# A change to a kernel

A Trainium2 kernel in raw Bass. Each change is traced through the code before it is run; then its result is given, and at the end why.

## The inputs

From the reference program:

~~~python
D_MODEL = 1024
BATCH = 1
SEQ = 512
DEPTH = 2
HEAD_DIM = 64
N_HEADS = D_MODEL // HEAD_DIM
A_GROUPS = ((128, 1), (512, 4), (2048, 16))
A_HEADS_PER_GROUP = N_HEADS // 4
A_HEADS = A_HEADS_PER_GROUP * len(A_GROUPS)
B_HEADS = N_HEADS - A_HEADS
GRID_W = 64
NA_ROWS_MAX = 8
NA_COLS = 16
NA_QCOLS = 16
T5_BUCKETS = 32
T5_MAX_DIST = 1024
CONV_WIDTH = 31
N_EXPERTS = 16
N_GROUPS = 4
TOP_K = 2
D_EXPERT = 512
ALPHA = (2 * DEPTH) ** 0.25
BETA = (8 * DEPTH) ** -0.25
LN_EPS = 1e-5
NEG = -1e30
kernel_name = "hybrid_dilated_natten_conformer_moe_encoder"
_drawn_inputs = setup_inputs
def setup_inputs(seed: int = 0) -> dict:
    key = jax.random.key(seed)
    ks = jax.random.split(key, 24)
    f32 = jnp.float32
    d = D_MODEL
    n_even = (DEPTH + 1) // 2
    n_odd = DEPTH // 2
    def nrm(k, shape, scale):
        return jax.random.normal(k, shape, f32) * scale
    return {
        'x': nrm(ks[0], (BATCH, SEQ, d), 1.0),
        'w_in_attn': nrm(ks[1], (n_even, d, 3 * d), d ** -0.5),
        'w_out_attn': nrm(ks[2], (n_even, d, d), d ** -0.5 * BETA),
        'rel_bias': nrm(ks[3], (T5_BUCKETS, A_HEADS), 0.2),
        'rpb_2d': nrm(ks[4], (n_even, B_HEADS, 2 * NA_ROWS_MAX - 1, 2 * NA_COLS - 1), 0.2),
        'w_pw1': nrm(ks[5], (n_odd, d, 2 * d), d ** -0.5),
        'b_pw1': nrm(ks[6], (n_odd, 2 * d), 0.02),
        'w_dw': nrm(ks[7], (n_odd, CONV_WIDTH, d), CONV_WIDTH ** -0.5),
        'b_dw': nrm(ks[8], (n_odd, d), 0.02),
        'conv_ln_g': 1.0 + nrm(ks[9], (n_odd, d), 0.05),
        'conv_ln_b': nrm(ks[10], (n_odd, d), 0.02),
        'w_pw2': nrm(ks[11], (n_odd, d, d), d ** -0.5 * BETA),
        'b_pw2': nrm(ks[12], (n_odd, d), 0.02),
        'ln_mix_g': 1.0 + nrm(ks[13], (DEPTH, d), 0.05),
        'ln_mix_b': nrm(ks[14], (DEPTH, d), 0.02),
        'ln_ffn_g': 1.0 + nrm(ks[15], (DEPTH, d), 0.05),
        'ln_ffn_b': nrm(ks[16], (DEPTH, d), 0.02),
        'w_router': nrm(ks[17], (d, N_EXPERTS), d ** -0.5),
        'router_bias': nrm(ks[18], (N_EXPERTS,), 0.01),
        'w_gate': nrm(ks[19], (DEPTH, N_EXPERTS, d, D_EXPERT), d ** -0.5),
        'w_up': nrm(ks[20], (DEPTH, N_EXPERTS, d, D_EXPERT), d ** -0.5),
        'w_down': nrm(ks[21], (DEPTH, N_EXPERTS, D_EXPERT, d), D_EXPERT ** -0.5 * BETA),
    }
def setup_inputs(seed=0):
    import zlib
    import numpy as np
    out = dict(_drawn_inputs(seed))
    spreads = {}
    factors = {'rel_bias': 3.398,
     'rpb_2d': 3.16,
     'b_pw1': 8.0,
     'b_dw': 3.338,
     'conv_ln_b': 3.807,
     'b_pw2': 3.007,
     'conv_ln_g': 2.758}
    for name, (base, spread) in spreads.items():
        noise = np.random.default_rng([zlib.crc32(name.encode()), seed]).standard_normal(out[name].shape)
        drawn = base * np.exp(spread * noise) if base else spread * noise
        out[name] = __import__('jax').numpy.asarray(drawn.astype(out[name].dtype))
    for name, factor in factors.items():
        out[name] = (out[name] * factor).astype(out[name].dtype)
    return out
~~~

## The kernel

This version passes the check below. Parts that the changes do not touch are left out, as marked.

~~~python
import math
from contextlib import ExitStack
import numpy as np
import concourse.bass as bass
from concourse import mybir
F32 = mybir.dt.float32
BF16 = mybir.dt.bfloat16
I32 = mybir.dt.int32
ALU = mybir.AluOpType
ACT = mybir.ActivationFunctionType
X_AXIS = mybir.AxisListType.X
P = 128
D = 1024
SEQ = 512
NT = SEQ // P
KD = D // P
HD = 64
GRID_W = 64
NE = 16
NG = 4
EPG = NE // NG
DE = 512
# ... lines 23 to 29 stand in the diff
SCALE = HD ** -0.5
SLOTS = 6
CH = 4096
NOVER = SEQ * 2 // P - 1
# ... lines 34 to 88 left out
def trunk(nc, x, w_in_attn, w_out_attn, rel_bias, rpb_2d, w_pw1, b_pw1, w_dw, b_dw, conv_ln_g,
# ... lines 90 to 92 left out
    with ctx:
        def sb(name, shape, dt=F32):
            return ctx.enter_context(nc.sbuf_tensor(name, shape, dt))
# ... lines 96 to 98 left out
        x_tok = sb("x_tok", [P, NT, D])
        x_feat = sb("x_feat", [P, KD, SEQ])
        K4 = 1024
        arena = sb("arena", [P, 73 * 256])
        def at(kib, n):
            return arena[:, kib * 256:kib * 256 + n]
# ... lines 105 to 109 left out
        bias = at(48, (4 * NB0 + 8) * P)
# ... lines 111 to 123 left out
        ln_g = at(16, D)
        ln_b = at(20, D)
        xg = at(24, 2 * D).rearrange("p (b n) -> p b n", b=2)
        xgT = at(32, 2 * D).rearrange("p (b k n) -> p b k n", b=2, k=KD)
        y_sb = at(40, 2 * D).rearrange("p (b n) -> p b n", b=2)
        hid = at(48, DE)
        sig = at(50, DE)
        hidT = at(52, DE).rearrange("p (k n) -> p k n", k=KE)
# ... lines 132 to 145 stand in the diff
        cvec = at(42, 64)
        crow = at(43, 1024)
        vrow = at(47, P)
        odd_taps = at(48, 512)
        bpw2 = at(52, D)
        ident = sb("ident", [P, P])
        ones = sb("ones", [P, P])
# ... lines 153 to 155 left out
        slot_bf = sb("slot_bf", [P, P], BF16)
        small = sb("small", [P, 96])
        window = sb("window", [P, 4, NX])
        nmax = sb("nmax", [P, 64])
        psum_e = sb("psum_e", [P, 64])
        rinv = sb("rinv", [P, 64])
        wr = sb("wr", [P, KD, NE])
# ... lines 163 to 170 stand in the diff
        bias_dn = nc.dram_tensor("bias_dn", [16, 4 * HW], F32).ap()
        xs = [nc.dram_tensor(f"xs{n}", [SEQ, D], F32).ap() for n in range(2)]
        Y = [nc.dram_tensor(f"Y{n}", [2 * SEQ, D], F32).ap() for n in range(2)]
# ... lines 174 to 187 left out
        S = {n: sem(n) for n in (
            "x_in", "consts", "bucket_in", "rel_in", "rpb_in", "router_in", "preset", "bf_ready",
            "row_mm", "row_cp", "row_out", "row_rep", "rpb_out", "bias_in", "bias_n", "biases_in", "xf0_mm", "xf0_cp",
# ... lines 191 to 204 stand in the diff
               "o_y", "p_chain")
        class Layer:
            def __init__(self, l):
                self.l = l
# ... lines 209 to 213 left out
            def wait(self, eng, name, v, i=None, k=0):
                v = self.value(name, v)
                eng.wait_ge(self[name], v if i is None else i * k + v)
        L = [Layer(l) for l in range(2)]
# ... lines 218 to 235 left out
        NU = len(UNITS)
        LAG = 2
# ... lines 238 to 257 left out
        def t3(v, b):
            return v.rearrange("p (a b) -> p a b", b=b)
# ... lines 260 to 265 left out
        m0, m1, msk = small_buf(64), small_buf(64), small_buf(64)
        mtmp = small_buf(64)
        g01 = small_buf(8)
        gden = small_buf(4)
        posm = small_buf(64)
        pos_bf = small_buf(32, BF16)
        msk_bf = small_buf(32, BF16)
        meta = small_buf(2 * NT * NE, BF16)
        idx_f = small_buf(4 * NE)
        idx_a = small_buf(NE)
        idxg = small_buf(NE, I32)
        idxs = small_buf(NE, I32)
# ... lines 278 to 298 left out
        def item_views(n):
            kind, what = ITEMS[n][:2]
            bank = ps[n % 4][:, :]
# ... lines 302 to 327 left out
        def load(sp, c, src, kk=KD):
            if c >= SLOTS:
                sp.wait_ge(*reader_done(c - SLOTS))
            sp.dma_start(slot(c, kk), src).then_inc(w_full[c % SLOTS], 16)
# ... lines 332 to 335 left out
        def _(sp):
            sp.dma_start(x_tok[:, :, :], x[0].rearrange("(t p) d -> p t d", p=P)).then_inc(S["x_in"], 16)
# ... lines 338 to 341 left out
            def experts(l):
# ... lines 343 to 353 left out
                with sp.Fori(0, ROUNDS) as i:
                    for u in range(2):
                        n = 2 + u
                        for which in range(3):
                            c = base + 2 + 3 * n + which
                            if which == 2:
                                m.wait(sp, "dn_mm", 2 * (n - 2) + 2, i, 4)
                            else:
                                m.wait(sp, "gu_mm", 2 * (n - 1) + which + 1, i, 4)
# ... lines 363 to 369 left out
                m.wait(sp, "nover", 1)
                n = sp.value_load(nover_i[0:1, 0:1], min_val=0, max_val=NOVER)
                with sp.If(n > 0):
                    with sp.Fori(0, n) as j:
                        m.wait(sp, "o_idx", 1, j, 1)
                        sp.sem_inc(S["passed"], 1)
                        e = sp.value_load(over_e_i[0:1, 0:1], min_val=0, max_val=NE - 1)
                        for which in range(3):
                            if which:
                                m.wait(sp, "o_mm", which, j, 3)
                            dst = over_w.rearrange("p (k n) -> p k n", k=KE if which == 2 else KD)
                            sp.dma_start(dst, expert_w(e, which)).then_inc(m["o_w"], 16)
            experts(0)
            for c, col in enumerate((0, 1024, 512, 1536)):
                load(sp, CONV + c, pk(w_pw1[0])[:, :, col:col + 512])
# ... lines 385 to 390 stand in the diff
                return pe.matmul(out_, lhsT, rhs, start=first, stop=last)
            def to_features(t, m, mm_sem, cp_sem):
                for half in range(2):
                    n = 2 * t + half
# ... lines 395 to 399 left out
                    ins.then_inc(m[mm_sem], 1)
# ... lines 401 to 406 left out
            for n in range(NROW):
# ... lines 408 to 410 left out
                mm(ps[n % 2][0:12, 0:c1 - c0], rel_sb[:, :], bucket_sb[0:33, c0:c1]).then_inc(S["row_mm"], 1)
# ... lines 412 to 415 left out
            for n, (kind, what, c, col) in enumerate(ITEMS):
# ... lines 417 to 420 left out
                w, bank = slot(c), ps[n % 4]
# ... lines 422 to 441 left out
            def scores(u):
# ... lines 443 to 446 left out
                bank = 2 * (u % 2)
# ... lines 448 to 498 left out
            def mixer_out(l, src, c0, ready):
                m = L[l]
                def logits(t):
# ... lines 502 to 505 left out
                    ins.then_inc(m["logit_mm"], 1)
# ... lines 507 to 528 left out
            def routing(l):
                m = L[l]
                m.wait(pe, "mask", 1)
                mk = t3(msk_bf, NE)
                for t in range(NT):
                    for a in range(t):
                        mm(ps[0][:, t * NE:(t + 1) * NE], ones_bf[:, :], mk[:, a], a == 0, False)
                    mm(ps[0][:, t * NE:(t + 1) * NE], before_bf[:, :], mk[:, t], t == 0, True)
                for t in range(NT):
# ... lines 538 to 548 stand in the diff
                    par = e % 2
                    m.wait(pe, f"g_full{par}", 16 * (e // 2 + 1), i, 16)
                    if e > 0:
                        m.wait(pe, "xt_cpA", e, i, 2)
                        m.wait(pe, "xt_cpV", e, i, 2)
                    for half in range(2):
# ... lines 555 to 573 left out
                def down(e, i=None):
                    m.wait(pe, "ht_cp", e + 1, i, 2)
                    if e > 0:
                        m.wait(pe, "y_cpA", e, i, 2)
                        m.wait(pe, "y_cpV", e, i, 2)
                    c = base + (47 if e == 15 else 4 + 3 * e)
                    filled(pe, c, i)
                    for half in range(2):
# ... lines 582 to 584 left out
                        ins.then_inc(m["dn_mm"], 1)
# ... lines 586 to 607 left out
            def more_tiles(l):
                m = L[l]
                m.wait(pe, "nover", 1)
                m.wait(pe, "y_cpA", NE)
                m.wait(pe, "y_cpV", NE)
                n = pe.value_load(nover_i[0:1, 0:1], min_val=0, max_val=NOVER)
                om = ometa.rearrange("p (k t c) -> p k t c", k=2, t=NT)
                with pe.If(n > 0):
                    with pe.Fori(0, n) as j:
# ... lines 617 to 626 left out
                        for half in range(2):
                            m.wait(pe, "o_w", 16 * (half + 1), j, 48)
# ... lines 629 to 638 left out
                        for half in range(2):
                            for k in range(KE):
                                ins = mm(ps[5 + half][:, :], hidT[:, k, :],
                                         over_w.rearrange("p (k n) -> p k n", k=KE)[:, k, half * 512:(half + 1) * 512],
                                         k == 0, k == KE - 1)
# ... lines 644 to 650 stand in the diff
                for c in range(8):
                    ins = pe.transpose(ps[5][:, c * 32:c * 32 + NTAP], crow[0:NTAP, c * P:(c + 1) * P], ident[0:NTAP, 0:NTAP])
                ins.then_inc(S["cvec_mm"], 1)
                L[0].wait(pe, "xf2_cp", 2 * NT)
                def side_taps(c):
                    pe.wait_ge(S["u_ready"], c + 1)
# ... lines 657 to 666 stand in the diff
                        ch = CONV + 2 * (c // 4) + gate
                        if c % 4 == 0:
                            filled(pe, ch)
                        if c >= 2:
                            pe.wait_ge(S["u_ready"], c - 1)
                        for k in range(KD):
                            ins = mm(ps[2 * gate + c % 2][:, :], slot(ch)[:, k, (c % 4) * P:(c % 4 + 1) * P], x_feat[:, k, :],
# ... lines 674 to 678 left out
                for c in range(8):
                    pe.wait_ge(S["conv_done"], c + 1)
                    ins = mm(ps[4][:, :], ones[:, :], conv_o[:, c, :], c == 0, c == 7)
                ins.then_inc(S["csum_mm"], 1)
                for c in range(8):
                    pe.wait_ge(S["c_sq"], c + 1)
                    mm(ps[5][:, :], ones[:, :], csq[:, c % 2, :], c == 0, c == 7).then_inc(S["cvar_mm"], 1)
# ... lines 686 to 697 left out
        def _(act):
# ... lines 699 to 704 left out
            def features_copy(t, m, mm_sem, cp_sem):
                for half in range(2):
                    m.wait(act, mm_sem, 2 * t + half + 1)
                    copy(x_feat[:, 4 * half:4 * half + 4, t * P:(t + 1) * P],
                         ps[6 + half][:, :].rearrange("p (k n) -> p k n", k=4)).then_inc(m[cp_sem], 1)
# ... lines 710 to 723 left out
            act.dma_start(small[:, :], c_small).then_inc(S["consts"], 16)
# ... lines 725 to 760 left out
            for step in range(NU + LAG + 1):
                parts = parts_of(step - LAG) if LAG <= step < NU + LAG else []
                if parts:
                    part_copy(parts[0])
                if step < NU:
                    exponentials(step)
                for n in parts[1:]:
                    part_copy(n)
# ... lines 769 to 781 stand in the diff
                m.wait(act, "logit_mm", NT)
                act.activation(scores_s, ps[5][:, 0:NT * NE], ACT.Sigmoid).then_inc(m["score"], 1)
            def experts(l):
                m = L[l]
# ... lines 786 to 795 left out
                def hidden_copy(e, i=None):
                    m.wait(act, "ht_mm", e + 1, i, 2)
                    if e >= 1:
                        m.wait(act, "dn_mm", 2 * e, i, 4)
                    copy(hidT, ps[4][:, :].rearrange("p (k n) -> p k n", k=KE)).then_inc(m["ht_cp"], 1)
                def rows_out(e, i=None):
                    m.wait(act, "dn_mm", 2 * e + 1, i, 4)
# ... lines 803 to 808 stand in the diff
                hidden_copy(0)
                silu(1)
                rows_copy(2)
                rows_out(0)
# ... lines 813 to 832 left out
            def more_tiles(l):
                m = L[l]
                m.wait(act, "nover", 1)
                n = act.value_load(nover_i[0:1, 0:1], min_val=0, max_val=NOVER)
                with act.If(n > 0):
                    with act.Fori(0, n) as j:
                        m.wait(act, "o_mm", 1, j, 3)
# ... lines 840 to 851 stand in the diff
                copy(taps[:, :, 0:NTAP], ps[5][:, 0:256].rearrange("p (c n) -> p c n", c=8)[:, :, 0:NTAP])\
                    .then_inc(S["cvec_cp"], 1)
                act.wait_ge(S["act_chain"], 1)
                act.wait_ge(S["cvec_cp"], 1)
# ... lines 856 to 863 stand in the diff
                    diagonals(c)
                    act.wait_ge(S["pw1_mm"], 2 * c + 2)
                    if c >= 2:
                        act.wait_ge(S["u_ready"], c - 1)
                    act.activation(gsig[:, c % 2, :], ps[2 + c % 2][:, :], ACT.Sigmoid, bias=cvec[:, 8 + c:9 + c])\
                        .then_inc(S["gate_sig"], 1)
                for c in range(8):
                    act.wait_ge(S["c_dev"], c + 1)
                    if c >= 2:
                        act.wait_ge(S["cvar_mm"], c - 1)
                    act.activation(csq[:, c % 2, :], conv_o[:, c, :], ACT.Square).then_inc(S["c_sq"], 1)
                act.wait_ge(S["c_ve"], 1)
                act.activation(crstd, crstd, ACT.Sqrt).then_inc(S["c_std"], 1)
                for c in range(8):
                    act.wait_ge(S["c_z"], c + 1)
                    act.activation(conv_o[:, c, :], conv_o[:, c, :], ACT.Silu, bias=cvec[:, 32 + c:33 + c],
                                   scale=cvec[:, 24 + c:25 + c]).then_inc(S["c_act"], 1)
# ... lines 881 to 890 left out
        def _(dve):
            link = Chain(dve, S["dve_chain"])
            tt, ts, stt = dve.tensor_tensor, dve.tensor_scalar, dve.scalar_tensor_tensor
# ... lines 894 to 917 left out
            def logits(u):
                kind, j, t = UNITS[u]
                bank = 2 * (u % 2)
# ... lines 921 to 924 left out
                if kind == "dilated":
                    biased(lg[:, 0:512], ps[bank][:, :], bias0[:, j, (NT - 1 - t) * P:(2 * NT - 1 - t) * P], 2 * u)
                    biased(lg[:, 512:768], ps[bank + 1][:, 0:256], bias12[:, j, :], 2 * u + 1).then_inc(S["sc_read"], 1)
                    dve.wait_ge(S["sc_read"], u + 1)
                    dve.reduce_max(nmax[:, u:u + 1], mx[:, 2 * u:2 * u + 2], X_AXIS, negate=True).then_inc(S["nmax"], 1)
                else:
# ... lines 931 to 934 left out
                    tt(lg[:, 0:nk].rearrange("p (b r c) -> p b r c", r=8, c=16),
                       ps[bank][:, 0:nk].rearrange("p (b r c) -> p b r c", r=8, c=16), win, ALU.add).then_inc(S["sc_read"], 1)
                    dve.wait_ge(S["sc_read"], u + 1)
                    link(biased(lg[:, 0:nk], lg[:, 0:nk], bias_n[:, j, P * x0:P * x0 + nk], 2 * u))
                    ts(nmax[:, u:u + 1], mx[:, 2 * u:2 * u + 1], -1.0, None, ALU.mult).then_inc(S["nmax"], 1)
            def normalize(u):
                nk = P * key_blocks(u)
                dve.wait_ge(S["probs"], u + 1)
                link(dve.reciprocal(rinv[:, u:u + 1], psum_e[:, u:u + 1]))
                ts(probs[:, u % 4, 0:nk], probs[:, u % 4, 0:nk], rinv[:, u:u + 1], None, ALU.mult).then_inc(S["pnorm"], 1)
            for u in range(NU):
                logits(u)
# ... lines 947 to 961 stand in the diff
            def mixer(l):
                m = L[l]
                if l == 1:
                    dve.wait_ge(S["xres"], NT)
                else:
                    dve.wait_ge(S["res_in"], 16)
                for t in range(NT):
                    for half in range(2):
                        n = 2 * t + half
                        m.wait(dve, "mo_mm", n + 1)
                        row = x_tok[:, t, 512 * half:512 * (half + 1)]
                        if l == 0:
                            stt(row, x_res[:, t, 512 * half:512 * (half + 1)], ALPHA, ps[n % 4][:, :], ALU.mult, ALU.add).then_inc(m["mo_read"], 1)
                        else:
                            tt(row, ps[n % 4][:, :], row, ALU.add).then_inc(m["mo_read"], 1)
                    m.wait(dve, "mo_read", 2 * t + 2)
                    if t == 0:
                        m.wait(dve, "lnp_in", 32)
                    norm(t, m, "ln_ve", "ln_std", "ln_done", *((ln_g0, ln_b0) if l == 0 else (ln_g, ln_b)))
            def routing(l):
# ... lines 982 to 987 stand in the diff
                tt(q[:, :, 0:3], a[:, :, 0:3], a[:, :, 1:4], ALU.add)
                tt(q[:, :, 3:5], a[:, :, 0:2], a[:, :, 2:4], ALU.add)
                link(tt(q[:, :, 5:6], a[:, :, 0:1], a[:, :, 3:4], ALU.add))
                link(dve.reduce_max(gtop, q, X_AXIS))
                link(dve.reduce_max(gmax, t3(gtop, NG), X_AXIS))
                link(tt(t3(geq, NG), t3(gtop, NG), gmax.unsqueeze(2).broadcast_to([P, NT, NG]), ALU.is_equal))
                link(tt(t3(geq, NG), t3(geq, NG), on4(0, NG, NT), ALU.mult))
# ... lines 995 to 1003 left out
                link(tt(t3(ties, 16), t3(ties, 16), on4(4, 16, NT), ALU.mult))
                link(tt(beats, beats, ties, ALU.add))
                link(dve.reduce_sum(t3(rank, EPG), g4(beats), X_AXIS))
                ts(r0, rank, 0.0, None, ALU.is_equal)
                link(ts(r1, rank, 1.0, None, ALU.is_equal))
                for dst, r in ((m0, r0), (m1, r1)):
                    last = tt(g4(dst), by_group, t3(r, EPG).unsqueeze(2).broadcast_to([P, NT, NG, EPG]), ALU.mult)
# ... lines 1011 to 1016 stand in the diff
                link(dve.reduce_sum(g01[:, 4:8], t3(mtmp, NE), X_AXIS))
                link(tt(gden, g01[:, 0:4], g01[:, 4:8], ALU.add))
# ... lines 1019 to 1043 stand in the diff
                link(tt(tmp, tmp, f4[:, :, 0], ALU.add))
                link(tt(tmp, tmp, f4[:, :, 1], ALU.add))
                link(dve.tensor_copy(rows_in, tmp))
                tt(rows_out, tmp, f4[:, :, 2], ALU.add).then_inc(m[done], 1)
            def experts(l):
                m = L[l]
# ... lines 1050 to 1055 left out
                def hidden(e, i=None):
# ... lines 1057 to 1060 left out
                    tt(hid, ps[1][:, :], sig, ALU.mult).then_inc(m["hid"], 1)
                def rows_out(e, i=None):
                    m.wait(dve, "dn_mm", 2 * e + 2, i, 4)
                    if e >= 2:
                        m.wait(dve, f"s_done{e % 2}", 16 * (e // 2), i, 16)
                    dve.tensor_copy(y_sb[:, e % 2, 512:1024], ps[6][:, :]).then_inc(m["y_cpV"], 1)
# ... lines 1067 to 1087 left out
            def more_tiles(l):
                m = L[l]
                n = dve.value_load(nover_i[0:1, 0:1], min_val=0, max_val=NOVER)
                with dve.If(n > 0):
                    m.wait(dve, "s_done0", 16 * 8)
                    m.wait(dve, "gu_mm", 32)
                    m.wait(dve, "y_cpA", NE)
# ... lines 1095 to 1115 left out
                    parts = small[:, 36:52].rearrange("p (t c) -> p t c", t=NT)
# ... lines 1117 to 1120 left out
                    with dve.Fori(0, n) as j:
# ... lines 1122 to 1146 left out
                        tt(hid, ps[1][:, :], sig, ALU.mult).then_inc(m["o_cp"], 1)
# ... lines 1148 to 1150 left out
                        for half in range(2):
                            last = dve.tensor_copy(y_sb[:, 0, 512 * half:512 * (half + 1)], ps[5 + half][:, :])
                        last.then_inc(m["o_y"], 1)
# ... lines 1154 to 1170 stand in the diff
                def gated(c):
                    dve.wait_ge(S["gate_sig"], c + 1)
                    if c >= 3:
                        dve.wait_ge(S["side_mm"], c - 2)
                    stt(upad[:, c % 3, PAD:PAD + SEQ], ps[c % 2][:, :], cvec[:, c:c + 1], gsig[:, c % 2, :],
                        ALU.add, ALU.mult).then_inc(S["u_ready"], 1)
# ... lines 1177 to 1187 stand in the diff
                            ins = ts(sums[0], u[:, 0:SEQ], taps[:, c, 0:1], cvec[:, 16 + c:17 + c], ALU.mult, ALU.add)
                        elif j == 1:
                            if c >= 1:
                                dve.wait_ge(S["conv_done"], c)
                            ins = ts(sums[1], u[:, 1:1 + SEQ], taps[:, c, 1:2], None, ALU.mult)
                        else:
                            ins = stt(sums[j % 2], u[:, j:j + SEQ], taps[:, c, j:j + 1], sums[j % 2], ALU.mult, ALU.add)
                        ins.then_inc(S["tap"], 1)
                        n += 1
                    dve.wait_ge(S["side_mm"], c + 1)
                    dve.wait_ge(S["tap"], n - 1)
                    tt(sums[0], ps[6 + c % 2][:, :], sums[0], ALU.add).then_inc(S["tap"], 1)
                    n += 1
                    dve.wait_ge(S["tap"], n)
                    tt(sums[0], sums[0], odd_taps, ALU.add).then_inc(S["conv_done"], 1)
                dve.wait_ge(S["csum_mm"], 1)
                link(ts(cmean, ps[4][:, :], 1.0 / D, None, ALU.mult))
                for c in range(8):
                    tt(conv_o[:, c, :], conv_o[:, c, :], cmean, ALU.subtract).then_inc(S["c_dev"], 1)
                dve.wait_ge(S["cvar_mm"], 8)
                ts(crstd, ps[5][:, :], 1.0 / D, LN_EPS, ALU.mult, ALU.add).then_inc(S["c_ve"], 1)
                dve.wait_ge(S["c_std"], 1)
                link(dve.reciprocal(crstd, crstd))
                for c in range(8):
                    tt(conv_o[:, c, :], conv_o[:, c, :], crstd, ALU.mult).then_inc(S["c_z"], 1)
# ... lines 1213 to 1224 left out
        def _(pool):
# ... lines 1226 to 1231 left out
            pool.dma_start(bias_dn.rearrange("c n -> (c n)").rearrange("(o c n) -> o c n", o=1, c=16),
                           rpb_row[0:1, :].unsqueeze(1).broadcast_to([1, 16, 4 * HW])).then_inc(S["rpb_out"], 16)
# ... lines 1234 to 1240 left out
            pool.dma_start(bias.rearrange("p (b n) -> p b n", n=P), src).then_inc(S["biases_in"], 16)
            def norm_params(g, b, done, to_g=ln_g, to_b=ln_b):
                pool.dma_start(to_g, over_partitions(g)).then_inc(done, 16)
# ... lines 1244 to 1249 stand in the diff
                m = L[l]
                for t in range(NT):
                    m.wait(pool, "ln_done", t + 1)
                    pool.dma_start(xs[l][t * P:(t + 1) * P, :], x_tok[:, t, :]).then_inc(m["xs_st"], 16)
                norm_params(ln_ffn_g[l], ln_ffn_b[l], m["lnp2_in"])
# ... lines 1255 to 1257 left out
                def gather(e, at_e, i=None):
                    par = e % 2
                    if e >= 2:
                        m.wait(pool, "xt_mm", 2 * (e - 1), i, 4)
                        m.wait(pool, f"g_full{par}", 16 * (e // 2), i, 16)
                    column(idxg, at_e, curs[:, par:par + 1])
                    pool.sem_inc(S["passed"], 1)
                    pool.indirect_dma_start(
                        out=xg[:, par, :], out_offset=None, in_=xs[l],
                        in_offset=bass.IndirectOffsetOnAxis(ap=curs[:, par:par + 1], axis=0),
                        bounds_check=SEQ - 1, oob_is_err=False).then_inc(m[f"g_full{par}"], 16)
                def scatter(e, at_e, i=None):
                    par = e % 2
                    if e >= 2:
                        m.wait(pool, f"s_done{par}", 16 * (e // 2), i, 16)
                    column(idxs, at_e, curs[:, 2 + par:3 + par])
                    m.wait(pool, "y_cpA", e + 1, i, 2)
                    m.wait(pool, "y_cpV", e + 1, i, 2)
                    pool.sem_inc(S["passed"], 1)
                    pool.indirect_dma_start(
                        out=Y[l], out_offset=bass.IndirectOffsetOnAxis(ap=curs[:, 2 + par:3 + par], axis=0),
                        in_=y_sb[:, par, :], in_offset=None,
                        bounds_check=2 * SEQ - 1, oob_is_err=False).then_inc(m[f"s_done{par}"], 16)
                chain(pool.memset(xg, 0.0))
                m.wait(pool, "idx", 1)
                m.wait(pool, "xs_st", 16 * NT)
                gather(0, 0)
                gather(1, 1)
# ... lines 1286 to 1291 stand in the diff
                    for e in (2, 3):
                        gather(e + 2, i * 2 + (e + 2), i)
                        scatter(e, i * 2 + e, i)
# ... lines 1295 to 1299 left out
                with pool.If(n > 0):
                    with pool.Fori(0, n) as j:
                        m.wait(pool, "o_idx", 1, j, 1)
                        pool.sem_inc(S["passed"], 1)
                        pool.indirect_dma_start(
                            out=xg[:, 0, :], out_offset=None, in_=xs[l],
                            in_offset=bass.IndirectOffsetOnAxis(ap=curs[:, 4:5], axis=0),
                            bounds_check=SEQ - 1, oob_is_err=False).then_inc(m["o_gath"], 16)
                        m.wait(pool, "o_y", 1, j, 1)
                        pool.sem_inc(S["passed"], 1)
                        pool.indirect_dma_start(
                            out=Y[l], out_offset=bass.IndirectOffsetOnAxis(ap=curs[:, 5:6], axis=0),
                            in_=y_sb[:, 0, :], in_offset=None,
                            bounds_check=2 * SEQ - 1, oob_is_err=False).then_inc(m["o_scat"], 16)
# ... lines 1314 to 1319 stand in the diff
                    for v in (b_pw1, b_dw, conv_ln_g, conv_ln_b):
                        rows = v[0].rearrange("(r n) -> r n", n=P)
# ... lines 1322 to 1348 stand in the diff
def kernel(**inputs):
    import numpy as _np
    import concourse.bacc as _bacc
    from concourse import mybir as _mybir
# ... lines 1353 to 1364 left out
~~~

## The check

Each version is built for the chip and then run in the instruction-level simulator with its race detector on. The run must end, and the outputs must be finite and agree with the reference within bounds. A version can fail by a data race, a semaphore race, a deadlock, NaN or inf, wrong values, a read of memory that it has not written, or a refusal by the build. The simulator fills memory that was never written with NaN and refuses most reads of bytes that still belong to an earlier tile. The race detector takes semaphore waits and drains, with what follows from them, as order. Queue order serves between TensorE's matmuls and transposes, except in the row-tile case below; on another engine it does not order a compute instruction's write after an earlier compute instruction's read, whatever the distance. It also counts as data races, when nothing orders them, two engines on one PSUM bank and 32-partition quadrant, reads included; two matmuls from different row tiles of one tiling mode into one bank and quadrant; and two Pool instructions in which different Q7 cores both read or both write the same 16 partitions, the cores being counted from each operand's start partition. A wait on an engine's compute instruction covers its earlier compute instructions. Most reads of SBUF or PSUM bytes last written under another tensor's name are refused, padding included.

## Change 1, to the kernel above

~~~diff
--- before.py
+++ after.py
@@ -23,7 +23,7 @@
 KE = DE // P
 NTAP = 31
 PAD = NTAP // 2
-NPE = 5
+NPE = [5] * 7 + [10]
 ALPHA = 4 ** 0.25
 LN_EPS = 1e-5
 NEG = -1e30
@@ -132,14 +132,14 @@
         picks = at(0, 4096).bitcast(BF16).rearrange("p (t e n) -> p t e n", t=NT, e=NE)
         over_w = at(0, 4096)
         over_picks = at(54, 512).bitcast(BF16).rearrange("p (a t n) -> p a t n", a=2, t=NT)
-        yload = at(24, 4 * D).rearrange("p (b k n) -> p b k n", b=2, k=2)
+        yload = [at(kib, 2 * D).rearrange("p (k n) -> p k n", k=2) for kib in (24, 32, 0, 8)]
         rsm = at(56, 16 * 256)
         conv_o = at(0, 4096).rearrange("p (c n) -> p c n", c=8)
         NPAD = SEQ + 2 * PAD
         upad = at(24, 3 * 544).rearrange("p (b n) -> p b n", b=3)
         gsig = at(31, 2 * 512).rearrange("p (b n) -> p b n", b=2)
-        diag = at(63, 2 * NPE * P).rearrange("p (b j n) -> p b j n", b=2, j=NPE)
-        csq = at(69, 2 * 512).rearrange("p (b n) -> p b n", b=2)
+        diag = at(63, 2 * max(NPE) * P).rearrange("p (b j n) -> p b j n", b=2, j=max(NPE))
+        csq = at(24, 2 * 512).rearrange("p (b n) -> p b n", b=2)
         cmean = at(37, 512)
         crstd = at(39, 512)
         taps = at(41, 8 * 32).rearrange("p (c n) -> p c n", c=8)
@@ -163,8 +163,9 @@
         rb = sb("rb", [P, NE])
         mx = sb("mx", [P, 64])
         rel_sb = sb("rel_sb", [33, 12])
-        stats = sb("stats", [P, 2, 6])
-        mv = sb("mv", [P, 4])
+        stats = sb("stats", [P, NT, 2, 6])
+        mv = sb("mv", [P, NT, 5])
+        lnf = sb("lnf", [P, 2, KD])
         ps = [ctx.enter_context(nc.psum_tensor(f"ps{i}", [P, 512], F32)) for i in range(8)]
         bias_one = nc.dram_tensor("bias_one", [(4 * NB0 + 8) * RELW], F32).ap()
         bias_rep = nc.dram_tensor("bias_rep", [P, (4 * NB0 + 8) * RELW], F32).ap()
@@ -191,14 +192,15 @@
             "vg_mm", "vg_cp", "proj_mm", "proj_cpA", "proj_cpV", "scores", "sc_read", "nmax", "probs", "pnorm", "pT", "pT_cp",
             "pv", "evac", "res_in",
             "dve_chain", "pool_chain", "cvec_in", "cvec_mm", "cvec_cp", "pw1_mm", "gate_sig",
-            "u_ready", "conv_done", "csum_mm", "c_dev", "c_sq", "cvar_mm", "c_ve", "c_std",
+            "u_ready", "conv_done", "lnf_in", "csum_mm", "c_dev", "c_sq", "cvar_mm", "c_ve", "c_std",
             "c_z", "c_act", "diag", "side_mm", "tap", "bpw2_in", "xres", "store_out", "act_chain", "passed")}
         PER_LAYER = {
             "mo_mm": 8, "mo_read": 8, "ln_ve": NT, "ln_std": NT, "ln_done": NT, "xf_mm": 8, "xf_cp": 8, "lnp_in": 32,
-            "xs_st": 16 * NT, "lnp2_in": 32, "logit_mm": NT, "score": 1, "mask": 1, "pos_mm": 1, "picks": NT,
-            "idx_mm": 1, "idx": 1, "nover": 1, "g_full0": 128, "g_full1": 128, "s_done0": 128, "s_done1": 128,
+            "xs_st": 16 * NT, "lnp2_in": 32, "logit_mm": NT, "score": 1, "mask": 1, "pos_mm": 1, "picks": NG,
+            "idx_mm": NG, "idx": 2, "nover": 1, "g_full0": 128, "g_full1": 128, "s_done0": 128, "s_done1": 128,
             "xt_mm": 32, "xt_cpA": 16, "xt_cpV": 16, "gu_mm": 32, "silu": 16, "hid": 16, "ht_mm": 16, "ht_cp": 16,
-            "dn_mm": 32, "y_cpA": 16, "y_cpV": 16, "y_in0": 64, "y_in1": 64, "y_used": NT, "ln2_ve": NT,
+            "dn_mm": 32, "y_cpA": 16, "y_cpV": 16, "y_in0": 32, "y_in1": 32, "y_in2": 32, "y_in3": 32,
+            "x_scaled": NT, "y_all": 1, "ln2_rs": NT, "ln2_z": NT, "ln2_g": NT, "ln2_ve": NT,
             "ln2_std": NT, "ln2_done": NT, "xf2_mm": 8, "xf2_cp": 8}
         shared = {n: sem(n) for n in PER_LAYER}
         OWN = ("o_pick", "o_imm", "o_idx", "o_gath", "o_w", "o_mm", "o_tr", "o_silu", "o_cp", "o_scat", "o_chain",
@@ -385,6 +387,10 @@
             for c in range(2):
                 load(sp, CONV + 4 + c, kp(w_pw2[0])[:, :, c * 512:(c + 1) * 512])
             experts(1)
+            for t in range(NT):
+                L[1].wait(sp, "ln2_done", t + 1)
+                sp.dma_start(out[0].rearrange("(t p) d -> t p d", p=P)[t], x_tok[:, t, :]).then_inc(S["store_out"], 16)
+            sp.wait_ge(S["store_out"], 16 * NT)
         @block.tensor
         def _(pe):
             def mm(out_, lhsT, rhs, first=True, last=True):
@@ -538,11 +544,12 @@
                     ins = mm(ps[0][:, 4 * NE:5 * NE], ones_bf[:, :], mk[:, t], t == 0, t == NT - 1)
                 ins.then_inc(m["pos_mm"], 1)
                 mt = meta.rearrange("p (t e c) -> p t e c", t=NT, e=NE)
-                m.wait(pe, "picks", NT)
-                for e in range(NE):
-                    for t in range(NT):
-                        ins = mm(ps[1][:, 4 * e:4 * e + 4], picks[:, t, e, :], mt[:, t, e, :], t == 0, t == NT - 1)
-                ins.then_inc(m["idx_mm"], 1)
+                for g in range(NG):
+                    m.wait(pe, "picks", g + 1)
+                    for e in range(EPG * g, EPG * (g + 1)):
+                        for t in range(NT):
+                            ins = mm(ps[7 if g == 0 else 1][:, 4 * e:4 * e + 4], picks[:, t, e, :], mt[:, t, e, :], t == 0, t == NT - 1)
+                    ins.then_inc(m["idx_mm"], 1)
             def experts(l):
                 m, base = L[l], MOE[l]
                 def rows_T(e, i=None):
@@ -644,7 +651,7 @@
                         ins.then_inc(m["o_mm"], 1)
             def conv():
                 for t in range(NT):
-                    L[0].wait(pe, "ln2_done", t + 1)
+                    L[0].wait(pe, "ln2_z", t + 1)
                     to_features(t, L[0], "xf2_mm", "xf2_cp")
                 pe.wait_ge(S["cvec_in"], 16 * 5)
                 pe.transpose(ps[4][:, 0:40], vrow[0:40, :], ident[0:40, 0:40])
@@ -657,10 +664,10 @@
                     pe.wait_ge(S["diag"], c + 1)
                     if c >= 2:
                         pe.wait_ge(S["conv_done"], c - 1)
-                    for j in range(NPE):
-                        tap = NTAP - NPE + j
+                    for j in range(NPE[c]):
+                        tap = NTAP - NPE[c] + j
                         ins = mm(ps[6 + c % 2][:, :], diag[:, c % 2, j, :], upad[:, c % 3, tap:tap + SEQ],
-                                 j == 0, j == NPE - 1)
+                                 j == 0, j == NPE[c] - 1)
                     ins.then_inc(S["side_mm"], 1)
                 for c in range(8):
                     for gate in range(2):
@@ -769,13 +776,13 @@
                 done = step - LAG - 1
                 if done >= 0 and done % 2 == 1:
                     evacuate(done // 2)
-            def root(m, ve, std, n):
-                m.wait(act, ve, n)
-                act.activation(mv[:, 3:4], mv[:, 2:3], ACT.Sqrt).then_inc(m[std], 1)
+            def root(m, ve, std, t):
+                m.wait(act, ve, t + 1)
+                act.activation(mv[:, t, 3:4], mv[:, t, 2:3], ACT.Sqrt).then_inc(m[std], 1)
             def mixer(l):
                 m = L[l]
                 for t in range(NT):
-                    root(m, "ln_ve", "ln_std", t + 1)
+                    root(m, "ln_ve", "ln_std", t)
                     if t >= 1:
                         features_copy(t - 1, m, "xf_mm", "xf_cp")
                 features_copy(NT - 1, m, "xf_mm", "xf_cp")
@@ -803,6 +810,10 @@
                     if e >= 2:
                         m.wait(act, f"s_done{e % 2}", 16 * (e // 2), i, 16)
                     copy(y_sb[:, e % 2, 0:512], ps[5][:, :]).then_inc(m["y_cpA"], 1)
+                m.wait(act, "xs_st", 16 * NT)
+                m.wait(act, "xf_mm", 2 * NT)
+                for t in range(NT):
+                    act.activation(x_tok[:, t, :], x_tok[:, t, :], ACT.Copy, scale=ALPHA).then_inc(m["x_scaled"], 1)
                 rows_copy(0)
                 silu(0)
                 rows_copy(1)
@@ -840,12 +851,29 @@
                         act.activation(sig, ps[0][:, :], ACT.Silu).then_inc(m["o_silu"], 1)
             def moe_norm(l):
                 m = L[l]
+                m.wait(act, "y_all", 1)
                 for t in range(NT):
-                    root(m, "ln2_ve", "ln2_std", t + 1)
+                    for k in range(2):
+                        act.dma_start(yload[t][:, k, :], Y[l][k * SEQ + t * P:k * SEQ + (t + 1) * P, :])\
+                           .then_inc(m[f"y_in{t}"], 16)
+                def features(t):
+                    for half in range(2):
+                        m.wait(act, "xf2_mm", 2 * t + half + 1)
+                        for k in range(4 * half, 4 * half + 4):
+                            ins = act.activation(x_feat[:, k, t * P:(t + 1) * P], ps[6 + half][:, (k % 4) * P:(k % 4 + 1) * P],
+                                                 ACT.Identity, scale=lnf[:, 0, k:k + 1], bias=lnf[:, 1, k:k + 1])
+                        ins.then_inc(m["xf2_cp"], 1)
+                if l == 0:
+                    act.wait_ge(S["lnf_in"], 32)
+                for t in range(NT):
+                    root(m, "ln2_ve", "ln2_std", t)
+                    m.wait(act, "ln2_rs", t + 1)
+                    act.activation(x_tok[:, t, :], x_tok[:, t, :], ACT.Identity, scale=mv[:, t, 2:3], bias=mv[:, t, 4:5])\
+                       .then_inc(m["ln2_z"], 1)
                     if l == 0 and t >= 1:
-                        features_copy(t - 1, m, "xf2_mm", "xf2_cp")
+                        features(t - 1)
                 if l == 0:
-                    features_copy(NT - 1, m, "xf2_mm", "xf2_cp")
+                    features(NT - 1)
             def conv():
                 act.wait_ge(S["cvec_mm"], 1)
                 copy(cvec[:, 0:40], ps[4][:, 0:40]).then_inc(S["act_chain"], 1)
@@ -856,8 +884,8 @@
                 def diagonals(c):
                     if c >= 2:
                         act.wait_ge(S["side_mm"], c - 1)
-                    for j in range(NPE):
-                        tap = NTAP - NPE + j
+                    for j in range(NPE[c]):
+                        tap = NTAP - NPE[c] + j
                         ins = act.activation(diag[:, c % 2, j, :], ident[:, :], ACT.Copy, scale=taps[:, c, tap:tap + 1])
                     ins.then_inc(S["diag"], 1)
                 for c in range(8):
@@ -947,15 +975,17 @@
                 if u >= 1:
                     normalize(u - 1)
             normalize(NU - 1)
+            def moments(t, row, m, ve):
+                dve.bn_stats(stats[:, t, 0, :], row[:, 0:512])
+                link(dve.bn_stats(stats[:, t, 1, :], row[:, 512:1024]))
+                link(dve.bn_aggr(mv[:, t, 0:2], stats[:, t]))
+                ts(mv[:, t, 2:3], mv[:, t, 1:2], LN_EPS, None, ALU.add).then_inc(m[ve], 1)
             def norm(t, m, ve, std, done, g=ln_g, b=ln_b):
                 row = x_tok[:, t, :]
-                dve.bn_stats(stats[:, 0, :], row[:, 0:512])
-                link(dve.bn_stats(stats[:, 1, :], row[:, 512:1024]))
-                link(dve.bn_aggr(mv[:, 0:2], stats[:, :, :]))
-                ts(mv[:, 2:3], mv[:, 1:2], LN_EPS, None, ALU.add).then_inc(m[ve], 1)
+                moments(t, row, m, ve)
                 m.wait(dve, std, t + 1)
-                link(dve.reciprocal(mv[:, 2:3], mv[:, 3:4]))
-                link(ts(row, row, mv[:, 0:1], mv[:, 2:3], ALU.subtract, ALU.mult))
+                link(dve.reciprocal(mv[:, t, 2:3], mv[:, t, 3:4]))
+                link(ts(row, row, mv[:, t, 0:1], mv[:, t, 2:3], ALU.subtract, ALU.mult))
                 link(tt(row, row, g, ALU.mult))
                 tt(row, row, b, ALU.add).then_inc(m[done], 1)
                 m.wait(dve, done, t + 1)
@@ -982,6 +1012,9 @@
                 m = L[l]
                 g4 = lambda v: v.rearrange("p (t g i) -> p t g i", t=NT, g=NG)
                 pg = lambda v: v.rearrange("p (a i) -> p a i", i=EPG)
+                mt = meta.rearrange("p (t e c) -> p t e c", t=NT, e=NE)
+                parts = small[:, 36:52].rearrange("p (t c) -> p t c", t=NT)
+                link(dve.tensor_copy(mt, parts.unsqueeze(2).broadcast_to([P, NT, NE, 4])))
                 m.wait(dve, "score", 1)
                 link(tt(t3(sel, NE), t3(scores_s, NE), rb[:, :].unsqueeze(1).broadcast_to([P, NT, NE]), ALU.add))
                 a, q = pg(sel), t3(pairsum, 6)
@@ -1011,6 +1044,20 @@
                 link(last)
                 link(tt(msk, m0, m1, ALU.add))
                 dve.tensor_copy(msk_bf, msk).then_inc(m["mask"], 1)
+                link(ts(mt[:, :, :, 2], t3(m1, NE), float(SEQ), None, ALU.mult))
+                m.wait(dve, "pos_mm", 1)
+                link(stt(posm, ps[0][:, 0:64], 1.0, msk, ALU.add, ALU.mult))
+                link(dve.tensor_copy(pos_bf, posm))
+                def pick(g):
+                    e = slice(EPG * g, EPG * (g + 1))
+                    tt(picks[:, :, e, :], slot_bf[:, :].unsqueeze(1).unsqueeze(1).broadcast_to([P, NT, EPG, P]),
+                       t3(pos_bf, NE)[:, :, e].unsqueeze(3).broadcast_to([P, NT, EPG, P]), ALU.is_equal).then_inc(m["picks"], 1)
+                pick(0)
+                pick(1)
+                slots_to_rows(link, m, "idx_mm", "idx", ps[7][:, 0:4 * EPG], idx_f[:, 0:4 * EPG], EPG, idxg[:, 0:EPG],
+                              idxs[:, 0:EPG], idx_a[:, 0:EPG])
+                pick(2)
+                pick(3)
                 link(tt(mtmp, m0, scores_s, ALU.mult))
                 link(dve.reduce_sum(g01[:, 0:4], t3(mtmp, NE), X_AXIS))
                 link(tt(mtmp, m1, scores_s, ALU.mult))
@@ -1019,25 +1066,16 @@
                 link(dve.reciprocal(gden, gden))
                 link(tt(g01.rearrange("p (k t) -> p k t", k=2), g01.rearrange("p (k t) -> p k t", k=2),
                         gden.unsqueeze(1).broadcast_to([P, 2, NT]), ALU.mult))
-                mt = meta.rearrange("p (t e c) -> p t e c", t=NT, e=NE)
-                parts = small[:, 36:52].rearrange("p (t c) -> p t c", t=NT)
-                link(dve.tensor_copy(mt, parts.unsqueeze(2).broadcast_to([P, NT, NE, 4])))
-                link(ts(mt[:, :, :, 2], t3(m1, NE), float(SEQ), None, ALU.mult))
-                m.wait(dve, "pos_mm", 1)
-                link(stt(posm, ps[0][:, 0:64], 1.0, msk, ALU.add, ALU.mult))
-                link(dve.tensor_copy(pos_bf, posm))
-                for t in range(NT):
-                    tt(picks[:, t], slot_bf[:, :].unsqueeze(1).broadcast_to([P, NE, P]),
-                       t3(pos_bf, NE)[:, t].unsqueeze(2).broadcast_to([P, NE, P]), ALU.is_equal).then_inc(m["picks"], 1)
+                slots_to_rows(link, m, "idx_mm", "idx", ps[1][:, 4 * EPG:64], idx_f[:, 4 * EPG:64], NE - EPG, idxg[:, EPG:NE],
+                              idxs[:, EPG:NE], idx_a[:, EPG:NE], count=NG)
                 link(dve.tensor_copy(cnt, ps[0][:, 64:80]))
                 for j in range(3):
                     last = ts(ind[:, 16 * j:16 * (j + 1)], cnt, float(P * (j + 1)), None, ALU.is_gt)
                 link(last)
                 link(dve.reduce_sum(nov_f, ind, X_AXIS))
                 dve.tensor_copy(nover_i, nov_f).then_inc(m["nover"], 1)
-                slots_to_rows(link, m, "idx_mm", "idx", ps[1], idx_f, NE, idxg, idxs, idx_a)
-            def slots_to_rows(link, m, mm_sem, done, bank, f, n, rows_in, rows_out, tmp, j=None):
-                m.wait(dve, mm_sem, 1, j, 1)
+            def slots_to_rows(link, m, mm_sem, done, bank, f, n, rows_in, rows_out, tmp, j=None, count=1):
+                m.wait(dve, mm_sem, count, j, 1)
                 link(dve.tensor_copy(f, bank[:, 0:4 * n]))
                 f4 = t3(f, 4)
                 link(ts(tmp, f4[:, :, 3], -4096.0, 4096.0, ALU.mult, ALU.add))
@@ -1154,17 +1192,29 @@
                         m.wait(dve, "o_scat", 16, j, 16)
             def moe_norm(l):
                 m = L[l]
+                def gain(t):
+                    m.wait(dve, "ln2_z", t + 1)
+                    tt(x_tok[:, t, :], x_tok[:, t, :], ln_g, ALU.mult).then_inc(m["ln2_g"], 1)
+                def scale_and_shift(t):
+                    m.wait(dve, "ln2_std", t + 1)
+                    link(dve.reciprocal(mv[:, t, 2:3], mv[:, t, 3:4]))
+                    stt(mv[:, t, 4:5], mv[:, t, 0:1], -1.0, mv[:, t, 2:3], ALU.mult, ALU.mult).then_inc(m["ln2_rs"], 1)
                 for t in range(NT):
-                    par = t % 2
                     row = x_tok[:, t, :]
-                    m.wait(dve, f"y_in{par}", 32 * (t // 2 + 1))
-                    link(ts(yload[:, par, 0, :], yload[:, par, 0, :], g01[:, t:t + 1], None, ALU.mult))
-                    link(stt(row, row, ALPHA, yload[:, par, 0, :], ALU.mult, ALU.add))
-                    stt(row, yload[:, par, 1, :], g01[:, 4 + t:5 + t], row, ALU.mult, ALU.add).then_inc(m["y_used"], 1)
-                    m.wait(dve, "y_used", t + 1)
-                    if t == 0:
+                    m.wait(dve, "x_scaled", t + 1)
+                    m.wait(dve, f"y_in{t}", 32)
+                    if l == 1 and t == 0:
                         m.wait(dve, "lnp2_in", 32)
-                    norm(t, m, "ln2_ve", "ln2_std", "ln2_done")
+                    link(stt(row, yload[t][:, 0, :], g01[:, t:t + 1], row, ALU.mult, ALU.add))
+                    if t >= 1:
+                        scale_and_shift(t - 1)
+                    link(stt(row, yload[t][:, 1, :], g01[:, 4 + t:5 + t], row, ALU.mult, ALU.add))
+                    moments(t, row, m, "ln2_ve")
+                    if l == 1 and t >= 1:
+                        gain(t - 1)
+                scale_and_shift(NT - 1)
+                if l == 1:
+                    gain(NT - 1)
             def conv():
                 link(dve.memset(upad, 0.0))
                 dve.wait_ge(S["cvec_cp"], 1)
@@ -1177,11 +1227,11 @@
                 gated(0)
                 n = 0
                 for c in range(8):
-                    if c + 1 < 8:
-                        gated(c + 1)
                     u, sums = upad[:, c % 3, :], (conv_o[:, c, :], odd_taps)
                     dve.wait_ge(S["u_ready"], c + 1)
-                    for j in range(NTAP - NPE):
+                    for j in range(NTAP - NPE[c]):
+                        if j == 14 and c + 1 < 8:
+                            gated(c + 1)
                         if j >= 2:
                             dve.wait_ge(S["tap"], n - 1)
                         if j == 0:
@@ -1244,6 +1294,8 @@
                 pool.dma_start(to_b, over_partitions(b)).then_inc(done, 16)
             pool.wait_ge(S["scores"], NU)
             pool.dma_start(x_res, x[0].rearrange("(t p) d -> p t d", p=P)).then_inc(S["res_in"], 16)
+            for k, v in enumerate((ln_ffn_g[0], ln_ffn_b[0])):
+                pool.dma_start(lnf[:, k, :], v.rearrange("(p k) -> p k", p=P)).then_inc(S["lnf_in"], 16)
             pool.wait_ge(S["sc_read"], NU)
             norm_params(ln_mix_g[0], ln_mix_b[0], L[0]["lnp_in"], ln_g0, ln_b0)
             def moe(l):
@@ -1286,6 +1338,7 @@
                 for e in (0, 1):
                     gather(e + 2, e + 2)
                     scatter(e, e)
+                m.wait(pool, "idx", 2)
                 per, first = 4, chain.n
                 with pool.Fori(0, ROUNDS) as i:
                     chain.shift = i * per
@@ -1314,6 +1367,7 @@
                         m.wait(pool, "o_scat", 16, j, 16)
                 m.wait(pool, "s_done0", 16 * 8)
                 m.wait(pool, "s_done1", 16 * 8)
+                pool.sem_inc(m["y_all"], 1)
                 if l == 0:
                     pool.dma_start(crow[0:NTAP, :], w_dw[0]).then_inc(S["cvec_in"], 16)
                     at_row = 0
@@ -1322,27 +1376,24 @@
                         k = rows.shape[0]
                         pool.dma_start(vrow[at_row:at_row + k, :], rows).then_inc(S["cvec_in"], 16)
                         at_row += k
-                for t in range(NT):
-                    if t >= 2:
-                        m.wait(pool, "y_used", t - 1)
-                    for k in range(2):
-                        pool.dma_start(yload[:, t % 2, k, :], Y[l][k * SEQ + t * P:k * SEQ + (t + 1) * P, :])\
-                            .then_inc(m[f"y_in{t % 2}"], 16)
                 if l == 0:
                     pool.dma_start(bpw2, over_partitions(b_pw2[0])).then_inc(S["bpw2_in"], 16)
             moe(0)
-            L[0].wait(pool, "ln2_done", NT)
+            pool.wait_ge(S["bpw2_in"], 16)
+            L[0].wait(pool, "lnp2_in", 32)
+            link(pool.tensor_scalar(ln_b, ln_b, ALPHA, None, ALU.mult))
+            link(pool.tensor_tensor(bpw2, bpw2, ln_b, ALU.add))
+            link(pool.tensor_scalar(ln_g, ln_g, ALPHA, None, ALU.mult))
+            for t in range(NT):
+                L[0].wait(pool, "xf2_mm", 2 * t + 2)
+                link(pool.tensor_tensor(x_tok[:, t, :], x_tok[:, t, :], ln_g, ALU.mult))
+                pool.tensor_tensor(x_tok[:, t, :], x_tok[:, t, :], bpw2, ALU.add).then_inc(S["xres"], 1)
+            pool.wait_ge(S["xres"], NT)
             norm_params(ln_mix_g[1], ln_mix_b[1], L[1]["lnp_in"])
-            L[0].wait(pool, "xf2_mm", 2 * NT)
-            pool.wait_ge(S["bpw2_in"], 16)
-            for t in range(NT):
-                link(pool.tensor_scalar(x_tok[:, t, :], x_tok[:, t, :], ALPHA, None, ALU.mult))
-                pool.tensor_tensor(x_tok[:, t, :], x_tok[:, t, :], bpw2, ALU.add).then_inc(S["xres"], 1)
             moe(1)
             for t in range(NT):
-                L[1].wait(pool, "ln2_done", t + 1)
-                pool.dma_start(out[0].rearrange("(t p) d -> t p d", p=P)[t], x_tok[:, t, :]).then_inc(S["store_out"], 16)
-            pool.wait_ge(S["store_out"], 16 * NT)
+                L[1].wait(pool, "ln2_g", t + 1)
+                pool.tensor_tensor(x_tok[:, t, :], x_tok[:, t, :], ln_b, ALU.add).then_inc(L[1]["ln2_done"], 1)
 _INS = ['x', 'w_in_attn', 'w_out_attn', 'rel_bias', 'rpb_2d', 'w_pw1', 'b_pw1', 'w_dw', 'b_dw', 'conv_ln_g',
         'conv_ln_b', 'w_pw2', 'b_pw2', 'ln_mix_g', 'ln_mix_b', 'ln_ffn_g', 'ln_ffn_b', 'w_router', 'router_bias',
         'w_gate', 'w_up', 'w_down']
~~~

### Trace

1. Hunks in diff order.
 - `NPE` becomes a list, five for chunks 0–6 and ten for chunk 7.
 - `yload` becomes four 8 KiB views at 24, 32, 0 and 8 KiB; `diag` grows to 63–73; `csq` moves to 24–28.
 - `stats` and `mv` gain a token-tile index; `lnf` is new.
 - Semaphores: `lnf_in`; `picks` and `idx_mm` 4, `idx` 2; `y_in0..3`, `x_scaled`, `y_all`, `ln2_rs`, `ln2_z`, `ln2_g`.
 - SP stores the output. PE does picks by group, group 0 into `ps[7]`; conv waits `ln2_z`.
 - ACT scales x_tok, loads Y, normalizes, and applies `lnf` during feature copies.
 - DVE: `moments`, early indices in `routing`, new `moe_norm`, `gated` moved to j == 14.
 - Pool: `lnf` loads, wait on `idx` 2, `y_all`, residual with folded gain and bias, final `ln_b` add.

2. Space. `diag` starts at 63·256 = 16128 floats and takes 2·10·128 = 2560, ending at 18688 = 73·256, exactly the arena's end. `csq` shares bytes with `upad`. Can it be written while taps read? ACT waits `c_dev`; DVE raises that after `csum_mm`, which needs `conv_done` 8. That follows the last `dve.wait_ge(S["side_mm"], c + 1)` and the last tap. Closed.

3. Does `diag` parity 1, now at 68–73, hit live `rsm` bytes (56–72)? `g01` is read in `moe_norm`; PE reaches `cvec_mm` only after the `ln2_z` of all tiles, and each `ln2_z` follows both `g01` reads. Parity 1 is first written at c = 1, after ACT waited for `pw1_mm` 2, whose weights SP loads after its `nover_i` read. Nothing is left open there.

4. Tap counts. c = 0: j runs 0..25; c = 7: PE takes taps 21..30 and DVE 0..20. Both reach j == 14, and c = 7 skips `gated`. `gated(c+1)` does not touch `tap`, so `n` stays exact. It overwrites slot (c+1)%3, last read by chunk c−2: `side_mm` ≥ c−1 covers PE, and `conv_done` c, waited at j == 1, covers DVE. `u_ready` still needs nothing later than taps below 14, so no cycle appears.

5. Early indices. PE writes `ps[7][:, 0:16]`, counts `idx_mm` 1, then uses `ps[1]`. DVE reads `ps[7]` after 1 and `ps[1][:, 16:64]` after `count=NG` = 4. Pool's `gather(0..3)` use index columns 0..3, covered by `idx` 1; the loop starts after `idx` 2. Could expert 0's gate matmul overwrite `ps[1]` or the counts in `ps[0]` before DVE reads them? The matmul consumes rows partly copied by DVE (`xt_cpV`), later in DVE's queue than `routing`; a wait on that copy covers earlier DVE work. The exact PE lines are left out, but a consumer of both copies needs that wait. `mt` is filled early: DVE has by then passed all eight `mo_mm` and the waited norm, so the arena's attention data are finished with.

6. `x_scaled`. ACT waits `xs_st` 64 and `xf_mm` 8, the two readers of x_tok, and the stores themselves follow `ln_done`. Copy with an immediate scale matches what the Trainium skill states of ACTIVATE: func(scale·in + bias). No conflict here.

7. Y loads. Pool raises `y_all` after `s_done0`, `s_done1` 128 and each overflow `o_scat`. Bytes 0–16 held `picks` and `over_w`; their last PE reads precede the scatters. Bytes 24–40 held `xg` and `xgT`, likewise consumed. Each `y_in{t}` gets two loads, 32. Ordered.

8. `mv` exchange, t = 0: DVE adds epsilon into `mv[:,0,2]` and raises `ln2_ve`; ACT takes the root into column 3; DVE waits `ln2_std`, writes the reciprocal through `link`, then column 4 = −mean·rstd, `ln2_rs`; ACT waits for it. t = 3 is served by the trailing `scale_and_shift(NT - 1)`. Values: z·rstd − mean·rstd is the normalized row. `lnf` is laid out "(p k)", matching the `pk(w_pw1[0])` weights contracted with x_feat. For the residual, Pool forms z·(ALPHA·g) + (b_pw2 + ALPHA·b), waiting `lnp2_in`, `bpw2_in` and `xf2_mm` 2t+2. The algebra agrees.

9. Layer 1's tail: `gain(t)` multiplies and raises `m["ln2_g"]`; Pool adds `ln_b` and raises `L[1]["ln2_done"]`; SP stores. DVE's `lnp2_in` wait precedes both parameters' use. So the data order is sound; the counts need checking.

10. Which layers raise these two? `gain` runs only under `if l == 1`. Layer 0 therefore raises `ln2_g` zero times. `ln2_done` was raised by `norm` in both layers; `moe_norm` no longer calls `norm`, and the only increment left is Pool's final loop, `L[1]` only. Layer 0: zero; layer 1: four each.

11. How are they waited? Both names sit in `PER_LAYER` with NT = 4, and `shared = {n: sem(n) for n in PER_LAYER}` gives one semaphore for both layers. `wait` passes `v = self.value(name, v)`. The body of `value` is left out, but the table of per-layer totals with shared semaphores, and totals changed together with increments (`picks`, `idx_mm` 4, `idx` 2), serves as the layer-1 offset: l·total + v. Layer 1 work waits `picks` g+1 with the count already at 4, so such an offset is required for correct order.

12. With it, Pool's first `L[1].wait(pool, "ln2_g", t + 1)` is for 4 + 0 + 1 = 5. `ln2_g` reaches at most 4, after the trailing `gain(NT - 1)`. Pool stops for ever. SP's first wait on `ln2_done` also needs 5 and gets none. `ln2_z`, `ln2_rs`, `x_scaled`, `y_all` and `y_in{t}` are raised in both layers and their offsets hold; `xf2_mm` is waited only in layer 0.

13. Weighing. No race or wrong value was found in the earlier parts. The count fault is met on every schedule: Pool and SP are expected to block at the end of layer 1, no output row being stored. The one reservation is the unseen body of `value`. Forecast: a deadlock.

Verdict before the run: it deadlocks (chance of passing: 6 in 100).

### Result

The version failed with a data race.

~~~text
RaceCondition: Single-core race (core 0)
READ(arena) without proper synchronization with prior op WRITE(arena) which is DVE instruction #632, but this READ is only synchronized with DVE instructions through #631.
Prior Instruction I-4987 : DVE TensorScalarPtr wait:S[tap]>=208 out=[dt.float32@arena_set+3584:[[18688, 128], [1, 512]]] in=[dt.float32@arena_set+6708:[[18688, 128], [1, 512]], dt.float32@arena_set+10740:[[18688, 128], [1, 1]], dt.float32@arena_set+3584:[[18688, 128], [1, 512]]] op0=AluOpType.mult reverse0=False op1=AluOpType.add reverse1=False apply_transpose=False is_tensor_scalar_addr=False is_scalar_tensor_tensor=True is_tensor_tensor_scan=False negate_second_output=False  update:S[tap]++1
Current Instruction I-4990 : DVE TensorTensor wait:S[tap]>=209 out=[dt.float32@arena_set+3584:[[18688, 128], [1, 512]]] in=[dt.float32@ps7_set:[[512, 128], [1, 512]], dt.float32@arena_set+3584:[[18688, 128], [1, 512]]] op=AluOpType.add  update:S[tap]++1
~~~

## Trying a fix

Current I-4990 adds `ps7` to chunk 7 of `conv_o` at offset 3584; it waits `tap` 209. Prior I-4987 writes those bytes: its tap scalar 10740 is 10496 + 7·32 + 20, so j = 20. Chunks 0 to 6 raise `tap` 27 times each, 189; j = 20 makes 210. `NPE[7]` = 10 leaves 21 taps, so the last one is even and writes `sums[0]`. With 26 taps the last one wrote `odd_taps`, and `n - 1` sufficed. The join must wait for `n`, right for either parity; the wait inside the tap loop is correct.

Apart from this, steps 10 to 12 show `ln2_g` and `ln2_done` raised only in layer 1; with the likely offset of layer times total, their totals must be 0.

~~~diff
--- before.py
+++ after.py
@@ -201,6 +201,6 @@
             "xt_mm": 32, "xt_cpA": 16, "xt_cpV": 16, "gu_mm": 32, "silu": 16, "hid": 16, "ht_mm": 16, "ht_cp": 16,
             "dn_mm": 32, "y_cpA": 16, "y_cpV": 16, "y_in0": 32, "y_in1": 32, "y_in2": 32, "y_in3": 32,
-            "x_scaled": NT, "y_all": 1, "ln2_rs": NT, "ln2_z": NT, "ln2_g": NT, "ln2_ve": NT,
-            "ln2_std": NT, "ln2_done": NT, "xf2_mm": 8, "xf2_cp": 8}
+            "x_scaled": NT, "y_all": 1, "ln2_rs": NT, "ln2_z": NT, "ln2_g": 0, "ln2_ve": NT,
+            "ln2_std": NT, "ln2_done": 0, "xf2_mm": 8, "xf2_cp": 8}
         shared = {n: sem(n) for n in PER_LAYER}
         OWN = ("o_pick", "o_imm", "o_idx", "o_gath", "o_w", "o_mm", "o_tr", "o_silu", "o_cp", "o_scat", "o_chain",
@@ -1246,5 +1246,5 @@
                         n += 1
                     dve.wait_ge(S["side_mm"], c + 1)
-                    dve.wait_ge(S["tap"], n - 1)
+                    dve.wait_ge(S["tap"], n)
                     tt(sums[0], ps[6 + c % 2][:, :], sums[0], ALU.add).then_inc(S["tap"], 1)
                     n += 1
~~~

At the join `n` equals the increments of all issued taps, 210 in chunk 7, so the wait is reachable and covers j = 20; the final sum already waits for its own count. Zero totals make layer 1 wait for 1 to 4 on `ln2_g` and `ln2_done`, which it raises four times. The left-out body of `value` may treat a total differently, and layer 1's `moe_norm` was not reached before, so a further fault may show there. A pass is likelier than not. Chance of passing: 80 in 100.

The patched version passed the check.

The run confirms that both hunks together pass; it was not run on a chip. Waiting for `n` cures the race. In chunks 0–6 it also waits for j = 25, which the join does not read; the sum after it needs that tap anyway. The 210 at the join of chunk 7 counts 203 taps and the seven joins of chunks 0–6, not taps alone. The zero totals were not tested alone: the offset rests on the left-out body of `value`, a guess which the pass fits but does not prove.

## Why change 1 failed

The rule comes from the message: the detector wants a semaphore wait or a drain, or an order that follows from one, for a Vector read after a Vector write, even in queue order. Before the change the even tap count protected the join, since the one tap left out of the wait wrote the other accumulator.

The second fault, inferred and not reported, has its own rule: where a shared semaphore's per-layer total serves as the offset of a later layer's waits, it must equal what the earlier layer really raises. Too high a total can ask for a count that never comes; too low a total can let a wait pass early.

The Trainium skill says the DRAIN does not make a same-engine read-after-write safe, and reports stale tails. Here both operations run over the same 512 columns from the start, so stale data on a chip is possible but unsettled.

The trace in hindsight. Step 4 met the place and stopped short: "`n` stays exact" is true of the count, but it does not show that waiting for `n - 1` is enough. It checked that `gated` leaves the counter alone, and noted that chunk 7 runs taps 0..20. It never asked which instruction `n - 1` omits or which buffer that one writes; the printed `sums[j % 2]` answers both.

Steps 10–12 forecast a block on `ln2_g` and `ln2_done`. Layer 0 indeed raises neither, while both stood in `PER_LAYER` with NT. The hang is likely but was never seen: the race in the convolution comes before layer 1's `moe_norm`, and the patched version, which sets both totals to 0, passed without a run that kept them at NT.

Step 13's "No race or wrong value was found" inherits step 4's gap. Its ranking put a late stall first because the earlier race had been missed.

To carry over. When a change makes the trip count of a loop over alternating accumulators vary, recompute for each parity which operation a trailing `n - 1` wait omits and which accumulator that operation writes.
